# A change to a kernel

A Trainium2 kernel in raw Bass. Each change is traced through the code before it is run; then its result is given, and at the end why.

## The inputs

From the reference program:

~~~python
D_MODEL = 1024
BATCH = 1
SEQ = 256
DEPTH = 1
GLA_HEADS = 4
GLA_DK = 64
GLA_DV = 128
GLA_LOWRANK = 16
GLA_TAU = 16.0
GLA_CHUNK = 64
MOBA_HEADS = 8
MOBA_DH = 64
MOBA_BLOCK = 256
MOBA_TOPK = 3
MOBA_QCHUNK = 128
REL_BUCKETS = 32
REL_MAX_DIST = 128
MEM_LEN = 256
MEM_HEADS = 4
MEM_DH = 128
N_GROUPS = 4
EXPERTS_PER_GROUP = 8
N_EXPERTS = N_GROUPS * EXPERTS_PER_GROUP
TOPK_IN_GROUP = 2
D_EXPERT = 512
MOE_BLOCK = 128
EPS = 1e-6
GLA_QK = GLA_HEADS * GLA_DK
GLA_V = GLA_HEADS * GLA_DV
MOBA_W = MOBA_HEADS * MOBA_DH
MEM_W = MEM_HEADS * MEM_DH
IN_SPLITS = (GLA_QK, GLA_QK, GLA_V, GLA_V, GLA_LOWRANK, MOBA_W, MOBA_W, MOBA_W, D_MODEL, D_MODEL)
D_IN = sum(IN_SPLITS)
SPLIT_POINTS = tuple(sum(IN_SPLITS[:i + 1]) for i in range(len(IN_SPLITS) - 1))
DEPTH_2 = 2
DIFF_HEADS = 4
DIFF_HEAD_DIM = 64
DIFF_WIDTH = DIFF_HEADS * 2 * DIFF_HEAD_DIM
SB_HEADS = 8
SB_HEAD_DIM = 64
SB_WIDTH = SB_HEADS * SB_HEAD_DIM
IN_COLS = 3 * DIFF_WIDTH + 3 * SB_WIDTH + 2 * D_MODEL
def setup_inputs(seed=0):
    out = dict(first_inputs(seed))
    for name, value in second_inputs(seed + 1).items():
        if name != "x":
            out[name + "_2"] = value
    return out
def setup_inputs(seed=0):
    import zlib
    import numpy as np
    out = dict(_drawn_inputs(seed))
    spreads = {}
    factors = {'g_mem': 4.167,
     'g_cross': 3.888,
     'b_gate_2': 8.0,
     'diff_subln_2': 4.814,
     'norm_ffn_2': 3.074,
     'norm_final_2': 8.043,
     'g_moe': 3.242,
     'b_router_group': 8.0,
     'b_router_expert': 3.523}
    for name, (base, spread) in spreads.items():
        noise = np.random.default_rng([zlib.crc32(name.encode()), seed]).standard_normal(out[name].shape)
        drawn = base * np.exp(spread * noise) if base else spread * noise
        out[name] = __import__('jax').numpy.asarray(drawn.astype(out[name].dtype))
    for name, factor in factors.items():
        out[name] = (out[name] * factor).astype(out[name].dtype)
    return out
~~~

## The kernel

This version passes the check below. Parts that the changes do not touch are left out, as marked.

~~~python
import math
from contextlib import ExitStack
import concourse.bass as bass
import numpy as np
from concourse import mybir
F32 = mybir.dt.float32
F32R = mybir.dt.float32r
BF16 = mybir.dt.bfloat16
I32 = mybir.dt.int32
U32 = mybir.dt.uint32
ALU = mybir.AluOpType
ACT = mybir.ActivationFunctionType
AX = mybir.AxisListType.X
P = 128
T = 256
TB = T // P
D = 1024
KT = D // P
EPS = 1e-6
BIG = 1.0e30
# ... lines 21 to 27 stand in the diff
FT = FFN // P
RING = 6
LAYERS = 2
CA = dict(ident=(0, 128), later=(128, 128), earlier=(256, 128), ones=(384, 128), m64=(512, 64), iota=(576, 128),
          i100=(704, 8))
CA_W = 712
CB = dict(rope=(0, 128), cos=(128, 256), sin=(384, 256), causal=(640, 384), strict=(1024, 384))
CB_W = 1408
CC = dict(rev=(0, 128), buckets=(128, 384))
# ... lines 37 to 45 left out
def constants():
# ... lines 47 to 51 left out
    put(0, CA, "ident", np.eye(P))
# ... lines 53 to 56 left out
    put(0, CA, "iota", np.tile(np.arange(P) % SLOTS, (P, 1)))
# ... lines 58 to 83 left out
def group_plan():
# ... lines 85 to 103 left out
    for l in range(LAYERS):
# ... lines 105 to 107 left out
        for h in range(8):
# ... lines 109 to 112 left out
            s += [name for name, half in GATE_HALVES[h] if half == 0]
# ... lines 114 to 124 left out
    plan, use = {}, [0] * 8
    bank = 0
# ... lines 127 to 129 left out
        bank = (bank + 1) % 8
# ... lines 131 to 134 left out
    bank = 0
# ... lines 136 to 138 left out
        bank = (bank + 1) % 8
# ... lines 140 to 149 left out
RAW = 2
assert len(FIRST_CHUNKS) % RAW == 0 and len(LAYER_CHUNKS) % RAW == 0
MOE_USES = PAIRS
CHUNK = {}
# ... lines 154 to 165 left out
def build(nc, a, out):
    with ExitStack() as ctx:
        def sb(name, shape, dt=F32):
            return ctx.enter_context(nc.sbuf_tensor(name, shape, dt))
        def sem(name):
            return ctx.enter_context(nc.semaphore(name))
        tail = sb("tail", [P, 2048])
        xres = sb("xres", [P, KT, T])
        hn = sb("hn", [P, KT, T])
        hnr = sb("hnr", [P, 2, KT, T], F32R)
# ... lines 176 to 180 left out
        sm = sb("sm", [P, 96])
        cnt = sb("cnt", [P, 1], I32)
        with ExitStack() as over:
            G, SZ, KV, ring = (over.enter_context(nc.sbuf_tensor(n, [P, w], F32)) for n, w in (
                ("G", 6144),
                ("SZ", 4096),
                ("KV", 2048),
                ("ring", RING * 4096)))
            ring = ring[:, :].rearrange("p (s n) -> p s n", s=RING)
# ... lines 190 to 193 left out
        ps = [ctx.enter_context(nc.psum_tensor(f"bank{i}", [P, HALF], F32)) for i in range(8)]
        hankel_dram = nc.dram_tensor("hankel_rows", (8, 384), F32, kind="Internal").ap()
        def view(t, at, *dims):
            n = int(np.prod(dims))
            v = t[:, at:at + n]
            if len(dims) == 2:
                return v.rearrange("p (a b) -> p a b", b=dims[1])
            if len(dims) == 3:
                return v.rearrange("p (a b c) -> p a b c", b=dims[1], c=dims[2])
            return v
# ... lines 204 to 206 left out
        ident, later, earlier, ones, m64, iota, i100 = (const(ca, CA, n) for n in CA)
        rope, cosT, sinT, causal, strict = (const(cb, CB, n) for n in CB)
        eps_col = sm[:, 0:1]
# ... lines 210 to 212 left out
        wide = [ring[:, s, :].rearrange("p (k n) -> p k n", k=8) for s in range(RING)]
        tall = [ring[:, s, :].rearrange("p (k n) -> p k n", k=4) for s in range(RING)]
        tail_w = view(tail, 0, 2, 1024)
# ... lines 216 to 220 left out
        z_parts = (view(SKr, 2048, KT, T), view(SKr, 0, KT, T))
        hid_parts = (view(Gr, 0, FT, T), view(SKr, 0, FT, T))
        hid_raw = [view(TMP, 512 * i, 2, T) for i in range(3)]
# ... lines 224 to 226 left out
        x_tok = view(G, 4096, 2, 1024)
        mem_f, mem_n = view(SZ, 0, KT, T), view(G, 2048, KT, T)
        hankel = view(SZ, 2048, 8, T)
        rev, buckets, urow = G[:, 0:128], G[0:32, 128:512], G[0:8, 512:896]
        relb = G[0:32, 896:904]
        grows = G[0:NROWS, 1024:1152]
        bias = view(tail, 0, 8, T)
        kc, vc = view(KV, 0, 4, T), view(KV, 1024, TB, HALF)
        qg, kg, vg, rg = view(G, 0, 2, T), view(G, 512, 2, T), view(G, 1024, TB, HALF), view(G, 2048, 4, T)
        qm, km, vm = view(G, 3072, 4, T), view(G, 4096, 4, T), view(G, 5120, TB, HALF)
        og, om = view(G, 0, 4, T), qm
        walr, wau = view(cb, 0, KT, 16), cb[0:16, 128:384]
        wr, brow = view(cb, 384, KT, 36), cb[:, 672:708]
        alr = cb[0:16, 708:964]
        za, t1, bcum, dmid = (view(SZ, 512 * i, 2, T) for i in range(4))
        dlast = za
        ex = [view(SZ, 2048 + 512 * i, 2, T) for i in range(4)]
        att = [view(SZ, 1024 + 512 * i, HALF) for i in range(2)]
        states = view(SZ, 0, 3, 2, P)
        kdt = view(SQ, 0, TB, 2 * P)
        z1, z2 = view(SZ, 0, KT, T), view(SZ, 2048, KT, T)
        hsq, hroot = view(SQ, 0, 4, T), view(SQ, 1024, 4, T)
        prob = [TMP[:, 384 * i:384 * i + 384] for i in range(2)]
        probT = [TMP[:, 768 + 384 * i:768 + 384 * i + 384] for i in range(2)]
        stick = [TMP[:, 384 * i:384 * i + 384] for i in range(4)]
        qc, oc = view(G, 0, 4, T), view(G, 1024, 4, T)
# ... lines 253 to 264 stand in the diff
        rt = SZ[:, 3300:3600]
        lgT = SZ[0:36, 3600:3856]
        def small(at, n):
            return view(rt, at, TB, n)
        d4, e4, t4, oh4, eg = small(0, 4), small(8, 4), small(16, 4), small(24, 4), small(32, 32)
        ein, ein2, t8, oh1, oh2, w8, m8 = (small(96 + 16 * i, 8) for i in range(7))
        gm, rmin, m1, m2, dm, ex2, pg, w1, w2 = (small(208 + 2 * i, 1) for i in range(9))
        lam_s, lam_e, lam, subs = sm[:, 64:68], sm[:, 68:72], sm[:, 72:74], sm[:, 74:75]
        dq, dk, dv = view(G, 0, 4, T), view(G, 1024, 4, T), view(G, 2048, TB, HALF)
        bq, bk, bv = view(G, 3072, 4, T), view(G, 4096, 4, T), view(G, 5120, TB, HALF)
# ... lines 275 to 279 left out
        lamt = view(KV, 1536, LAYERS * 4, 64)
        y_out = view(G, 0, TB, D)
        bank_full = [sem(f"bank_full{i}") for i in range(8)]
        bank_free = [sem(f"bank_free{i}") for i in range(8)]
        slot_landed = [sem(f"slot_landed{i}") for i in range(RING)]
        over_landed = [sem(f"over_landed{i}") for i in range(RING)]
# ... lines 286 to 297 left out
        hsq_ready, og_ready, merged_ready = sem("hsq_ready"), sem("og_ready"), sem("merged_ready")
        logit_ready, exp_ready, prob_ready = sem("logit_ready"), sem("exp_ready"), sem("prob_ready")
        z_sig, rotated = sem("z_sigmoid"), sem("rotated")
        route_diff, route_exp, mask_ready, keys_ready, count_ready = (sem(n) for n in (
            "route_diff", "route_exp", "mask_ready", "keys_ready", "count_ready"))
        blank, passed, iota_moved = sem("blank"), sem("passed"), sem("iota_moved")
        sb_logs, sb_rem, sb_exp, sb_prob = (sem(n) for n in ("sb_logs", "sb_rem", "sb_exp", "sb_prob"))
        lam_sums, lam_exps, out_done = sem("lam_sums"), sem("lam_exps"), sem("out_done")
# ... lines 306 to 313 stand in the diff
            eng.wait_ge(bank_full[PLAN[name][0]], PLAN[name][1] + 1)
        def room(eng, name):
            if PLAN[name][1]:
                eng.wait_ge(bank_free[PLAN[name][0]], PLAN[name][1])
        def fin(ins, name):
            ins.then_inc(bank_full[PLAN[name][0]], 1)
        def emptied(eng, name):
            eng.wait_ge(bank_free[PLAN[name][0]], PLAN[name][1] + 1)
# ... lines 322 to 328 left out
        def landed(eng, name):
            slot, use = CHUNK[name]
            eng.wait_ge(slot_landed[slot], 32 * (use + 1))
        block = ctx.enter_context(nc.Block())
        @block.sync
        def _(sp):
# ... lines 335 to 342 left out
            def cols(w, at, n=HALF):
# ... lines 344 to 346 left out
            def fetch(slot, dst, src, k):
                h = k // 2
                sp.dma_start(dst[:, 0:h], src[:, 0:h]).then_inc(slot_landed[slot], 16)
                sp.dma_start(dst[:, h:k], src[:, h:k]).then_inc(slot_landed[slot], 16)
# ... lines 351 to 358 left out
            for i, (name, _) in enumerate(FIRST_CHUNKS):
                slot = i % RAW
                released(name)
                if name in offs:
                    fetch(slot, wide[slot], cols(w_in, offs[name]), 8)
                elif name in ("proj_gla", "proj_moba"):
                    fetch(slot, tall[slot], rows4(a["w_" + name][0]), 4)
                elif name in ("out0", "out1"):
                    fetch(slot, wide[slot], cols(a["w_out"][0], HALF * (name == "out1")), 8)
                elif name in ("ckv_k", "ckv_v"):
                    fetch(slot, wide[slot], cols(a["w_ckv"][0], HALF * (name == "ckv_v")), 8)
                elif name == "cq":
                    fetch(slot, wide[slot], cols(a["w_cq"][0], 0), 8)
                else:
                    fetch(slot, tall[slot], rows4(a["w_co"][0]), 4)
            def expert_pair(p, sems, before):
                for slot in ORDER:
                    w = (a["w_exp_down"], a["w_exp_gate"], a["w_exp_up"])[slot // 2][0]
                    k, dst = (8, wide[slot]) if slot >= 2 else (4, tall[slot])
                    src = w[2 * p + slot % 2].rearrange("(p k) n -> p k n", p=P)
                    before(slot)
                    h = k // 2
                    sp.dma_start(dst[:, 0:h], src[:, 0:h]).then_inc(sems[slot], 16)
                    sp.dma_start(dst[:, h:k], src[:, h:k]).then_inc(sems[slot], 16)
            def dense_used(slot):
# ... lines 384 to 390 stand in the diff
            for slot in range(RING):
                sp.wait_ge(m[uses[slot]], PAIRS)
            sp.wait_ge(count_ready, 1)
            most = sp.value_load(cnt[0:1, 0:1], min_val=0, max_val=T)
            with sp.If(most > SLOTS):
                o = moe_sems[1]
                expert_pair(0, over_landed, lambda slot: None)
                with sp.Fori(1, OVER_PASSES * PAIRS) as i:
                    expert_pair(i % PAIRS, over_landed, lambda slot: sp.wait_ge(o[uses[slot]], i))
                for slot in range(RING):
                    sp.wait_ge(o[uses[slot]], OVER_PASSES * PAIRS)
            for l in range(LAYERS):
                off2 = dict(dq=0, dk=512, dv=1024, sq=1536, sk=2048, sv=2560, ga0=3072, ga1=3584, gb0=4096, gb1=4608)
                for i, (name, _) in enumerate(LAYER_CHUNKS):
                    slot = i % RAW
                    if l or i >= RAW:
                        released(f"{name}.{l}")
                    if name in off2:
                        fetch(slot, wide[slot], cols(w_in2[l], off2[name]), 8)
                    elif name == "proj_diff":
                        fetch(slot, tall[slot], rows4(a["w_o_diff_2"][l]), 4)
                    elif name == "proj_sb":
                        fetch(slot, tall[slot], rows4(a["w_o_sb_2"][l]), 4)
                    elif name in ("out0", "out1"):
                        fetch(slot, wide[slot], cols(a["w_out_2"][l], HALF * (name == "out1")), 8)
                    elif name[:3] == "ffn":
                        j = int(name[3:])
                        w = a["w_ffn_in_2"][l]
                        for half in range(2):
                            sp.dma_start(wide[slot][:, :, 256 * half:256 * half + 256],
                                         cols(w, FFN * half + 256 * j, 256)).then_inc(slot_landed[slot], 16)
                    else:
                        fetch(slot, tall[slot], rows4(a["w_ffn_out_2"][l], 512 * int(name[4:])), 4)
# ... lines 424 to 426 left out
            for tb in range(TB):
                emptied(sp, f"yt{2 * tb}")
                emptied(sp, f"yt{2 * tb + 1}")
                sp.dma_start(out[0, tb * P:(tb + 1) * P, :], y_out[:, tb, :]).then_inc(out_done, 16)
            sp.wait_ge(out_done, 32)
        @block.gpsimd
        def _(pool):
# ... lines 434 to 437 left out
            pool.dma_start(hankel, bass.AP(hankel_dram.tensor, 0, [[1, P], [384, 8], [1, T]])).then_inc(hankel_in, 16)
            full(pool, "rank")
            pool.dma_start(cb[:, :], a["consts"][:, CA_W:CA_W + CB_W]).then_inc(cb_in, 16)
            pool.dma_start(lamt, bass.AP(a["diff_lambda_2"].tensor, 0, [[0, P], [1, LAYERS * 256]])
                           ).then_inc(lam_in, 16)
        @block.tensor
        def _(pe):
            mm, tr = nc.tensor.matmul, nc.tensor.transpose
            def linear_f(chunk, src, names, h_at):
                landed(pe, chunk)
                w = wide[CHUNK[chunk][0]]
                for j, name in enumerate(names):
                    room(pe, name)
                    for half in range(2):
                        mt = 2 * j + half
                        for k in range(KT):
                            if mt == 0:
                                pe.wait_ge(h_ready, h_at + k + 1)
                            m = mm(b(name)[:, T * half:T * half + T], w[:, k, P * mt:P * mt + P], src[:, k, :],
                                   start=k == 0, stop=k == KT - 1)
# ... lines 458 to 462 left out
            def split_tile(chunk, src, name, mt, fresh=None):
                half = mt % 2
                if half == 0:
                    room(pe, name)
                for k in range(KT):
# ... lines 468 to 470 left out
                    for i, (ws, xs) in enumerate(PASSES):
                        m = mm(b(name)[:, T * half:T * half + T], part(chunk, ws)[:, k, P * mt:P * mt + P], src[xs][:, k, :],
                               start=k == 0 and i == 0, stop=k == KT - 1 and i == 2)
                if half:
# ... lines 475 to 484 left out
            def split_t(chunk, names):
                for tb, name in enumerate(names):
                    room(pe, name)
                    for k in range(KT):
                        ready(chunk, k)
                        for i, (xs, ws) in enumerate(PASSES):
                            m = mm(b(name)[:, :], hn_parts[xs][:, k, P * tb:P * tb + P], part(chunk, ws)[:, k, :],
                                   start=k == 0 and i == 0, stop=k == KT - 1 and i == 2)
                    fin(m, name)
            def linear_t(chunk, src, names):
                landed(pe, chunk)
                w = wide[CHUNK[chunk][0]]
# ... lines 497 to 501 left out
            def norm_sum(name):
                n = NORMS.index(name)
                room(pe, name)
                sqv = view(SQ, 0, KT, T)
                for k in range(KT):
                    if k % 2 == 0:
                        pe.wait_ge(sq_ready, 4 * n + k // 2 + 1)
                    m = mm(b(name)[:, 0:T], ones, sqv[:, k, :], start=k == 0, stop=k == KT - 1)
                fin(m, name)
            def to_features(src, names, skip_room=False):
                for j, name in enumerate(names):
                    room(pe, name)
                    for kk in range(2):
                        for tb in range(TB):
                            m = tr(b(name)[:, kk * T + tb * P:kk * T + tb * P + P],
                                   src[:, tb, (2 * j + kk) * P:(2 * j + kk + 1) * P], ident)
# ... lines 518 to 520 left out
            m = tr(b("gains")[:, 0:NROWS], grows, ident[0:NROWS, 0:NROWS])
# ... lines 522 to 542 left out
            for k in range(KT):
                m = mm(b("alr")[0:16, 0:T], walr[:, k, :], hn[:, k, :], start=k == 0, stop=k == KT - 1)
# ... lines 545 to 561 left out
            def causal_turn(name, p):
                room(pe, name)
                tr(b(name)[:, 0:P], p[:, 0:P], ident)
                tr(b(name)[:, P:T], p[:, P:T], ident)
                m = tr(b(name)[:, T:T + P], p[:, T:T + P], ident)
# ... lines 567 to 574 left out
            for tb in range(TB):
                for t in range(2):
                    m = tr(b("kt")[:, T * tb + P * t:T * tb + P * t + P], ex[2][:, t, P * tb:P * tb + P], ident)
# ... lines 578 to 609 left out
            for par, name in ((0, "oe"), (1, "oo")):
                room(pe, name)
                r = 64 * par
                for h in range(4):
                    for tb in range(TB):
# ... lines 615 to 654 left out
            def merge_out(sfx, chunks, o_first, wait_first, o_second, wait_second, n):
                for chunk, o, names, wait in ((chunks[0], o_first, "pa", wait_first), (chunks[1], o_second, "pb", wait_second)):
                    wait()
                    landed(pe, chunk)
                    w = tall[CHUNK[chunk][0]]
                    for j in range(4):
                        name = f"{names}{j}{sfx}"
                        room(pe, name)
                        for half in range(2):
                            for k in range(4):
                                m = mm(b(name)[:, T * half:T * half + T], w[:, k, P * (2 * j + half):P * (2 * j + half) + P],
# ... lines 666 to 673 left out
            def cross_scores(h):
                room(pe, f"cs{h}")
                for tb in range(TB):
# ... lines 677 to 684 left out
            def cross_turn(h):
# ... lines 686 to 688 left out
                for kb in range(2):
                    for tb in range(TB):
                        m = tr(b(name)[:, T * kb + P * tb:T * kb + P * tb + P], cprob[h][:, tb, P * kb:P * kb + P], ident)
# ... lines 692 to 709 left out
            w = tall[CHUNK["co"][0]]
            for j in range(4):
                name = f"cw{j}"
                room(pe, name)
                for half in range(2):
                    for k in range(4):
                        m = mm(b(name)[:, T * half:T * half + T], w[:, k, P * (2 * j + half):P * (2 * j + half) + P],
# ... lines 717 to 721 left out
            for k in range(KT):
                pe.wait_ge(h_ready, 24 + k + 1)
                m = mm(b("routeT")[0:36, 0:T], wr[:, k, :], hn[:, k, :], start=k == 0, stop=k == KT - 1)
# ... lines 725 to 727 left out
            for tb in range(TB):
                m = tr(b("route")[:, 36 * tb:36 * tb + 36], lgT[:, P * tb:P * tb + P], ident[0:36, 0:36])
            fin(m, "route")
            for j in range(4):
                name = f"ht{j}"
                room(pe, name)
                for kk in range(4):
                    m = tr(b(name)[:, P * kk:P * kk + P], hn[:, 4 * (j % 2) + kk, P * (j // 2):P * (j // 2) + P], ident)
# ... lines 736 to 742 left out
            m = mm(b("rank")[:, 64:96], ones, msk[:, 1, :], start=False, stop=True)
            fin(m, "rank")
            for bank in range(8):
                pe.wait_ge(bank_free[bank], BEFORE_EXPERTS[bank])
            pe.wait_ge(blank, 1)
            for i in range(4):
                mm(ps[4 + i][:, :], zero[0:P, 0:P], zero[:, P:P + HALF], start=True, stop=False, skip_group_check=True)
            def gather(s, n):
# ... lines 751 to 811 stand in the diff
                o = moe_sems[1]
                with pe.Fori(0, OVER_PASSES) as q:
                    pe.wait_ge(blank, q + 2)
                    gather(o, q * (PAIRS + 1))
# ... lines 816 to 826 stand in the diff
            for i in range(4):
                emptied(pe, f"acc{i}")
            to_features(acc_sb, [f"at{j}" for j in range(4)])
            norm_sum("n_final")
            for l in range(LAYERS):
                x = f".{l}"
                norm_sum("n_attn" + x)
                split_f("dq" + x, z_parts, ["dq0" + x, "dq1" + x], (xg_split, 4 * l))
# ... lines 835 to 845 left out
                def diff_scores(h):
                    for i in range(2):
                        causal_scores(f"{('ds', 'de')[i]}{h}{x}", dq, dk, 2 * h + i)
# ... lines 849 to 900 left out
                for h in range(8):
# ... lines 902 to 906 left out
                    for name, half in GATE_HALVES[h]:
                        j = int(name[2])
                        split_tile(f"{name[:2]}{j // 2}{x}", hn_parts, name + x, 2 * (j % 2) + half)
# ... lines 910 to 919 left out
                for c in range(5):
                    for kk in range(4):
                        f = 4 * c + kk
                        ready(f"down{c}{x}", kk, 4)
                        if f % 2 == 0:
                            pe.wait_ge(hid_split, 11 * l + f // 2 + 1)
                        for mt in range(8):
                            for i, (ws, xs) in enumerate(PASSES):
                                m = mm(b(f"fo{mt // 2}{x}")[:, T * (mt % 2):T * (mt % 2) + T],
                                       part(f"down{c}{x}", ws)[:, kk, P * mt:P * mt + P], hid_parts[xs][:, f, :],
# ... lines 930 to 933 left out
                for mt in range(8):
                    for kk in range(2):
                        m = mm(b(f"fo{mt // 2}{x}")[:, T * (mt % 2):T * (mt % 2) + T], tail_w[:, kk, P * mt:P * mt + P],
                               hid_raw[10 % 3][:, kk, :], start=False, stop=kk == 1, skip_group_check=True)
# ... lines 938 to 940 left out
            for j in (0, 2, 1, 3):
                name = f"yt{j}"
                room(pe, name)
                for kk in range(4):
                    pe.wait_ge(h_ready, 8 * NORMS.index("n_last") + 4 * (j % 2) + kk + 1)
                    m = tr(b(name)[:, P * kk:P * kk + P], hn[:, 4 * (j % 2) + kk, P * (j // 2):P * (j // 2) + P], ident)
                fin(m, name)
        @block.scalar
        def _(act):
            A = nc.scalar.activation
# ... lines 951 to 959 left out
            act.dma_start(brow[:, 0:4], bass.AP(a["b_router_group"].tensor, 0, [[0, P], [1, 4]])).then_inc(router_in, 16)
            act.dma_start(brow[:, 4:36], bass.AP(a["b_router_expert"].tensor, 0, [[0, P], [1, 32]])).then_inc(router_in, 16)
            act.wait_ge(eps_ready, 1)
            def take(name, dst, scale=1.0, func=ACT.Copy):
# ... lines 964 to 966 left out
                freed(A(dst, src, func, scale=scale), name)
            def take_permuted(name, dst, k, part_of):
                n = HALF // k
                full(act, name)
                freed(A(dst.rearrange("t (k p) -> t p k", k=k)[:, n * part_of:n * part_of + n, :],
                        b(name)[:, :].rearrange("t (p k) -> t p k", k=k), ACT.Copy), name)
            def two(t, j):
                return t[:, 2 * j:2 * j + 2, :]
            def norm_squares(name, src, made=None, beside=None):
                for j in range(4):
# ... lines 977 to 980 left out
                    A(two(view(SQ, 0, KT, T), j), two(src, j), ACT.Square).then_inc(sq_ready, 1)
                    if beside:
                        beside(j)
            def norm_root(name):
# ... lines 985 to 987 left out
                freed(A(ffn_root if name.startswith("n_ffn") else root, b(name)[:, 0:T], ACT.Sqrt, bias=eps_col, scale=1.0 / D), name)
            def head_roots(names):
                for i, name in enumerate(names):
                    full(act, name)
                    freed(A(hroot[:, 2 * i:2 * i + 2, :], b(name)[:, :].rearrange("p (a b) -> p a b", b=T), ACT.Sqrt,
# ... lines 993 to 995 left out
            def high(chunk, halves=(0, 1)):
# ... lines 997 to 1002 left out
                for i in halves:
                    A(parts[:, 2 * (r % 2), 2048 * i:2048 * i + 2048], ring[:, CHUNK[chunk][0], 2048 * i:2048 * i + 2048],
                      ACT.Copy).then_inc(high_made, 1)
            def hn_highs(name, tiles=range(4)):
                for j in tiles:
                    act.wait_ge(h_ready, 8 * NORMS.index(name) + 2 * j + 2)
                    A(two(hn_parts[0], j), two(hn, j), ACT.Copy).then_inc(hn_high, 1)
            def z_highs(n):
                for j in range(4):
                    act.wait_ge(merged_ready, 4 * n + j + 1)
                    A(two(z_parts[0], j), two(z1, j), ACT.Copy).then_inc(z_high, 1)
# ... lines 1014 to 1031 left out
            link(A(t1, za, ACT.Abs))
            link(A(t1, t1, ACT.Exp, scale=-1.0))
            A(t1, t1, ACT.Ln, bias=1.0).then_inc(gla_softplus, 1)
            take("r0", two(rg, 0), func=ACT.Silu)
            take("r1", two(rg, 1), func=ACT.Silu)
# ... lines 1037 to 1041 left out
            for i, (src, scale) in enumerate(((dmid, 1), (dmid, -1), (dlast, -1), (bcum, 1))):
                A(ex[i], src, ACT.Exp, scale=scale / 16.0).then_inc(gla_exps, 1)
            def nm(i, j):
                return sm[:, 4 + 8 * (i % 2) + j:5 + 8 * (i % 2) + j]
            def sums(i, j):
                return sm[:, 20 + 8 * (i % 2) + j:21 + 8 * (i % 2) + j]
            def causal_exp(i, bufs):
                act.wait_ge(logit_ready, i + 1)
                for j, p in enumerate(bufs):
                    A(p[:, 0:P], p[:, 0:P], ACT.Exp, bias=nm(i, 2 * j), accum_out=sums(i, 2 * j))
                    last = A(p[:, P:384], p[:, P:384], ACT.Exp, bias=nm(i, 2 * j + 1), accum_out=sums(i, 2 * j + 1))
                last.then_inc(exp_ready, 1)
            def take_turned(name, i):
                full(act, name)
                freed(A(probT[i % 2], b(name)[:, 0:384], ACT.Copy), name)
# ... lines 1057 to 1078 left out
            def sigmoids(names):
                for z, name in ((z1, names[0]), (z2, names[1])):
                    emptied(act, name)
                    A(z, z, ACT.Sigmoid).then_inc(z_sig, 1)
# ... lines 1083 to 1088 left out
            def cross_exp(h):
# ... lines 1090 to 1092 left out
                for tb in range(TB):
                    last = A(cprob[h][:, tb, :], b(f"cs{h}")[:, T * tb:T * tb + T], ACT.Exp, bias=nm(i, tb),
# ... lines 1095 to 1099 left out
                    cross_exp(h + 1)
                take(f"ct{h}", cprobT[h % 2])
            norm_squares("n_moe", xres, [f"cw{j}" for j in range(4)])
            norm_root("n_moe")
            act.wait_ge(route_diff, 1)
            A(e4, d4, ACT.Exp).then_inc(route_exp, 1)
            act.wait_ge(route_diff, 2)
            A(ex2, dm, ACT.Exp).then_inc(route_exp, 1)
            for j in range(4):
# ... lines 1109 to 1123 stand in the diff
                act_pair(s, p, p)
            act.wait_ge(count_ready, 1)
            most = act.value_load(cnt[0:1, 0:1], min_val=0, max_val=T)
            with act.If(most > SLOTS):
                o = moe_sems[1]
                with act.Fori(0, OVER_PASSES) as q:
                    take_gather(o, q * (PAIRS + 1))
                    with act.Fori(0, PAIRS) as p:
                        act_pair(o, q * PAIRS + p, q * (PAIRS + 1) + p)
            for i in range(2):
                take(f"acc{i}", acc_sb[:, 0, HALF * i:HALF * i + HALF])
# ... lines 1135 to 1137 left out
            for l in range(LAYERS):
                x = f".{l}"
                def xg_highs(j):
                    act.wait_ge(xg_ready, 8 * l + 2 * j + 2)
                    A(two(z_parts[0], j), two(hn, j), ACT.Copy).then_inc(xg_high, 1)
# ... lines 1143 to 1149 left out
                if l == 0:
                    act.wait_ge(lam_sums, 1)
                    A(lam_e, lam_s, ACT.Exp).then_inc(lam_exps, 1)
# ... lines 1153 to 1158 left out
                def sb_exps(h):
                    for i in (h, h + 1):
                        full(act, f"bz{i}{x}")
                        last = A(stick[i % 4], b(f"bz{i}{x}")[:, 0:384], ACT.Abs, scale=64 ** -0.5)
                    link(last)
                    for i in (h, h + 1):
                        last = A(stick[i % 4], stick[i % 4], ACT.Exp, scale=-1.0)
                    link(last)
                def sb_softplus(h):
                    for i in (h, h + 1):
                        A(stick[i % 4], stick[i % 4], ACT.Ln, bias=1.0).then_inc(sb_logs, 1)
                def sb_weights(h):
                    emptied(act, f"ba{h}{x}")
                    A(stick[h % 4], lbeta[h % 2], ACT.Exp).then_inc(sb_exp, 1)
                def gates(names, z, g0, row):
                    for j, name in enumerate(names):
                        full(act, name)
                        for half in range(2):
                            last = A(z[:, 2 * (g0 + j) + half, :], b(name)[:, T * half:T * half + T], ACT.Identity,
                                     bias=gain("b_gate_2", 16 * l + row + 2 * (g0 + j) + half))
# ... lines 1179 to 1202 left out
                for h in range(8):
# ... lines 1204 to 1209 left out
                    for name, half in GATE_HALVES[h]:
                        if half:
# ... lines 1212 to 1228 left out
                for j in range(11):
                    emptied(act, f"fg{j}{x}")
                    A(hid_raw[j % 3], hid_raw[j % 3], ACT.Silu).then_inc(hid_silu, 1)
                    act.wait_ge(hid_scaled, 11 * l + j + 1)
                    A(two(hid_parts[0], j), hid_raw[j % 3], ACT.Copy).then_inc(hid_high, 1)
# ... lines 1234 to 1238 left out
            for j in range(2):
                take(f"yt{j}", y_out[:, 0, HALF * j:HALF * j + HALF])
        @block.vector
        def _(dve):
# ... lines 1243 to 1262 left out
            def norm_apply(name, src, dst, row, at=0):
                emptied(dve, name)
                link(v.reciprocal(root, root))
                for k in range(KT):
# ... lines 1267 to 1277 left out
            def over_tiles(t):
                return t.rearrange("p (a c) -> p a c", a=1).to_broadcast([P, 2, T])
# ... lines 1280 to 1321 left out
            v.tensor_tensor(chunks(dmid), chunks(bcum), chunks(bcum)[:, :, 31:32].to_broadcast([P, 8, 64]), ALU.subtract)
            v.tensor_tensor(chunks(dlast), chunks(bcum), chunks(bcum)[:, :, 63:64].to_broadcast([P, 8, 64]), ALU.subtract).then_inc(gla_diffs, 1)
# ... lines 1324 to 1333 left out
            decay = sm[:, 52:60].rearrange("p (a n) -> p a n", n=4)
# ... lines 1335 to 1339 left out
            def nm(i, j, n=1):
                return sm[:, 4 + 8 * (i % 2) + j:4 + n + 8 * (i % 2) + j]
            def sums(i, j, n=1):
                return sm[:, 20 + 8 * (i % 2) + j:20 + n + 8 * (i % 2) + j]
            def recs(i, j, n=1):
                return sm[:, 36 + 8 * (i % 2) + j:36 + n + 8 * (i % 2) + j]
# ... lines 1346 to 1365 left out
            for i, name in enumerate(("ae", "ao")):
                full(dve, name)
                mask = m64.bitcast(U32).rearrange("p (a c) -> p a c", a=1).to_broadcast([P, 8, 64])
# ... lines 1369 to 1478 left out
            for h in range(4):
# ... lines 1480 to 1482 left out
                for tb in range(TB):
# ... lines 1484 to 1499 left out
            freed(v.tensor_tensor(lg, b("route")[:, 0:72].rearrange("p (a c) -> p a c", c=36),
                                  brow.rearrange("p (a c) -> p a c", a=1).to_broadcast([P, TB, 36]), ALU.add), "route")
            emptied(dve, "route")
            def bc(t, n):
                return t.to_broadcast([P, TB, n])
            def first_of(dst, value, top, n, t):
                link(v.tensor_tensor(t, value, bc(top, n), ALU.is_equal))
                link(v.tensor_scalar(t, t, -100.0, None, ALU.mult))
                link(v.tensor_tensor(t, t, i100[:, 0:n].rearrange("p (a c) -> p a c", a=1).to_broadcast([P, TB, n]), ALU.add))
                link(v.tensor_reduce(rmin, t, AX, ALU.min))
                link(v.tensor_tensor(dst, t, bc(rmin, n), ALU.is_equal))
# ... lines 1511 to 1514 left out
            for tb in range(TB):
                last = v.tensor_tensor(eg[:, tb, :].rearrange("p (g e) -> p g e", g=4),
                                       lg[:, tb, 4:36].rearrange("p (g e) -> p g e", g=4),
                                       oh4[:, tb, :].rearrange("p (g a) -> p g a", a=1).to_broadcast([P, 4, 8]), ALU.mult)
            link(last)
            for tb in range(TB):
# ... lines 1521 to 1534 left out
            link(v.tensor_tensor(t8, oh1, bc(w1, 8), ALU.mult))
            link(v.tensor_tensor(w8, oh2, bc(w2, 8), ALU.mult))
            link(v.tensor_tensor(w8, w8, t8, ALU.add))
            link(v.tensor_tensor(m8, oh1, oh2, ALU.add))
            for dst, s8, s_done in ((wgt, w8, None), (msk, m8, mask_ready)):
                for tb in range(TB):
                    last = v.tensor_tensor(dst[:, tb, :].rearrange("p (g e) -> p g e", g=4),
                                           oh4[:, tb, :].rearrange("p (g a) -> p g a", a=1).to_broadcast([P, 4, 8]),
                                           s8[:, tb, :].rearrange("p (a e) -> p a e", a=1).to_broadcast([P, 4, 8]), ALU.mult)
# ... lines 1544 to 1551 stand in the diff
            full(dve, "rank")
            dve.wait_ge(mask_ready, 1)
            v.scalar_tensor_tensor(key[:, :, 0:NE], b("rank")[:, 0:64].rearrange("p (a c) -> p a c", c=NE), 1.0, msk,
                                   ALU.add, ALU.mult)
            link(v.reduce_max(gm[:, 0, :], b("rank")[:, 64:96], AX))
            freed(v.tensor_copy(cnt[:, :], gm[:, 0, :]), "rank")
            emptied(dve, "rank")
            v.tensor_scalar(key, key, -1.0, None, ALU.add).then_inc(count_ready, 1)
            dve.wait_ge(count_ready, 1)
# ... lines 1561 to 1604 stand in the diff
                take(f"acc{2 + i}", acc_sb[:, 1, HALF * i:HALF * i + HALF])
            residual([f"at{j}" for j in range(4)])
            for j in range(4):
                emptied(dve, f"at{j}")
            norm_apply("n_final", xres, xres, "g_final")
            dve.wait_ge(h_ready, 8 * NORMS.index("n_final") + 8)
            dve.wait_ge(lam_in, 16)
            lp = lamt.rearrange("p (a b) c -> p a b c", b=2)
            link(v.tensor_tensor(lamt[:, 0:8:2, :], lamt[:, 0:8:2, :], lamt[:, 1:8:2, :], ALU.mult))
            v.reduce_sum(lam_s, lamt[:, 0:8:2, :], AX).then_inc(lam_sums, 1)
            for l in range(LAYERS):
# ... lines 1616 to 1650 left out
                for j, (t, name) in enumerate(((dq, "rq0"), (dq, "rq1"), (dk, "rk0"), (dk, "rk1"))):
# ... lines 1652 to 1654 left out
                    freed(v.tensor_tensor(tmp, src_of(name + x, tmp), sinT.rearrange("p (a b) -> p a b", a=1).to_broadcast([P, 2, T]), ALU.mult), name + x)
                    link(v.tensor_tensor(tt, tt, cosT.rearrange("p (a b) -> p a b", a=1).to_broadcast([P, 2, T]), ALU.mult))
# ... lines 1657 to 1661 left out
                def diff_logits(h):
                    for j, (p, name) in enumerate(((p1[h % 2], f"ds{h}{x}"), (p2[h % 2], f"de{h}{x}"))):
# ... lines 1664 to 1768 left out
            for j in range(2, 4):
                take(f"yt{j}", y_out[:, 1, HALF * (j % 2):HALF * (j % 2) + HALF])
# ... lines 1771 to 1775 left out
def kernel(**inputs):
# ... lines 1777 to 1786 left out
    out = nc.dram_tensor("out_0", (1, T, D), F32, kind="ExternalOutput").ap()
# ... lines 1788 to 1790 left out
~~~

## The check

Each version is built for the chip and then run in the instruction-level simulator with its race detector on. The run must end, and the outputs must be finite and agree with the reference within bounds. A version can fail by a data race, a semaphore race, a deadlock, NaN or inf, wrong values, a read of memory that it has not written, or a refusal by the build. The simulator fills memory that was never written with NaN and refuses most reads of bytes that still belong to an earlier tile.

## Change 1, to the kernel above

~~~diff
--- before.py
+++ after.py
@@ -21,7 +21,7 @@
 HALF = 512
 NE = 32
 PAIRS = NE // 2
-SLOTS = 64
+SLOTS = 32
 OVER_PASSES = T // SLOTS - 1
 KEYS = NE + 2
 FFN = 2816
@@ -253,12 +253,12 @@
         cprob = [view(G, at, TB, T) for at in (2048, 2560, 4096, 4608)]
         cprobT = [view(G, 3072 + 512 * i, HALF) for i in range(2)]
         htok = view(G, 0, TB, D)
-        xe = view(G, 2048, KT, P)
-        y = G[:, 3072:4096]
+        xe = view(G, 2048, KT, 2 * SLOTS)
+        y = G[:, 3072:3072 + HALF]
         acc_sb = view(G, 4096, TB, D)
-        sel, selw = view(SZ, 0, TB, P), view(SZ, 256, TB, P)
+        sel, selw = view(SZ, 0, TB, 2 * SLOTS), view(SZ, 256, TB, P)
         selT = SZ[:, 512:768]
-        gsil, hid, hidT = SZ[:, 768:1280], SZ[:, 1280:1792], view(SZ, 1792, 4, P)
+        gu, gsil, hidT = SZ[:, 768:1280], view(SZ, 1280, 4, 2 * SLOTS), view(SZ, 1792, 4, 2 * SLOTS)
         key, wgt, msk = view(SZ, 2304, TB, KEYS), view(SZ, 2372, TB, NE), view(SZ, 2436, TB, NE)
         lg = view(SZ, 2500, TB, 36)
         zero = SZ[:, 2600:2920].bitcast(BF16)
@@ -306,8 +306,8 @@
         moe_sems = []
         for tag in ("", "over_"):
             moe_sems.append({n: sem(tag + n) for n in (
-                "gate_done", "up_done", "gather_done", "hidT_done", "selT_done", "y0_done", "y1_done",
-                "silu_made", "hid_made", "sel_made", "selw_made", "xe_a", "xe_d", "hidT_out", "selT_out", "y0_out", "y1_out")})
+                "gu_done", "gather_done", "guT_done", "selT_done", "y_done",
+                "gu_a", "gu_d", "silu_made", "sel_made", "selw_made", "xe_out", "hidT_out", "selT_out", "y_out")})
         def b(name):
             return ps[PLAN[name][0]]
         def full(eng, name):
@@ -384,7 +384,7 @@
                 used(sp, ("cq", "co", "out0", "out0", "out1", "out1")[slot])
             ORDER = (2, 3, 4, 5, 0, 1)
             m = moe_sems[0]
-            uses = ("y1_done", "y1_done", "gate_done", "gate_done", "up_done", "up_done")
+            uses = ("y_done", "y_done", "gu_done", "gu_done", "gu_done", "gu_done")
             expert_pair(0, slot_landed, dense_used)
             with sp.Fori(1, PAIRS) as p:
                 expert_pair(p, slot_landed, lambda slot: sp.wait_ge(m[uses[slot]], p))
@@ -751,61 +751,54 @@
                 pe.wait_ge(s["sel_made"], 4 * n + 4)
                 for k in range(KT):
                     for tb in range(TB):
-                        m = mm(ps[2 + k // 4][:, P * (k % 4):P * (k % 4) + P], htok[:, tb, P * k:P * k + P], sel[:, tb, :],
+                        m = mm(ps[2][:, 2 * SLOTS * k:2 * SLOTS * (k + 1)], htok[:, tb, P * k:P * k + P], sel[:, tb, :],
                                start=tb == 0, stop=tb == TB - 1)
                 m.then_inc(s["gather_done"], 1)
             def combine():
                 for tb in range(TB):
                     for half in range(2):
-                        m = mm(ps[4 + 2 * tb + half][:, :], selT[:, P * tb:P * tb + P], y[:, HALF * half:HALF * half + HALF],
+                        r = 64 * half
+                        m = mm(ps[4 + 2 * tb + half][:, :], selT[r:r + 64, P * tb:P * tb + P], y[r:r + 64, :],
                                start=False, stop=False, skip_group_check=True)
                 return m
             def pair(s, sl, n, g, lb):
-                for up in range(2):
-                    if up == 0:
-                        pe.wait_ge(s["xe_a"], g + 1)
-                        pe.wait_ge(s["xe_d"], g + 1)
-                        pe.wait_ge(s["y0_out"], n + 1)
-                    else:
-                        pe.wait_ge(s["y1_out"], n + 1)
-                    pe.wait_ge(sl[2 + 2 * up], n * 32 + 32)
-                    pe.wait_ge(sl[3 + 2 * up], n * 32 + 32)
-                    for k in range(KT):
-                        mm(ps[up][0:64, :], xe[:, k, 0:64], wide[2 + 2 * up][:, k, :], start=k == 0, stop=k == KT - 1)
-                        m = mm(ps[up][64:128, :], xe[:, k, 64:128], wide[3 + 2 * up][:, k, :], start=k == 0, stop=k == KT - 1)
-                    m.then_inc(s[("gate_done", "up_done")[up]], 1)
+                pe.wait_ge(s["xe_out"], g + 1)
+                for slot in range(2, RING):
+                    pe.wait_ge(sl[slot], n * 32 + 32)
+                for k in range(KT):
+                    for c in range(4):
+                        m = mm(ps[0][SLOTS * c:SLOTS * (c + 1), :], xe[:, k, SLOTS * (c % 2):SLOTS * (c % 2 + 1)],
+                               wide[2 + c][:, k, :], start=k == 0, stop=k == KT - 1)
+                m.then_inc(s["gu_done"], 1)
+                pe.wait_ge(s["y_out"], n + 1)
                 combine()
                 gather(s, g + 1)
-                pe.wait_ge(s["hid_made"], n + 1)
-                for kk in range(4):
-                    m = tr(ps[0][:, P * kk:P * kk + P], hid[:, P * kk:P * kk + P], ident)
-                m.then_inc(s["hidT_done"], 1)
                 pe.wait_ge(s["selw_made"], 4 * n + 4)
                 for tb in range(TB):
-                    m = tr(ps[1][:, P * tb:P * tb + P], selw[:, tb, :], ident)
+                    m = tr(ps[3][:, P * tb:P * tb + P], selw[:, tb, :], ident)
                 m.then_inc(s["selT_done"], 1)
+                pe.wait_ge(s["gu_a"], n + 1)
+                pe.wait_ge(s["gu_d"], n + 1)
+                for kk in range(4):
+                    m = tr(ps[1][:, P * kk:P * kk + P], gu[:, P * kk:P * kk + P], ident)
+                m.then_inc(s["guT_done"], 1)
                 pe.wait_ge(sl[0], n * 32 + (lb + 32))
                 pe.wait_ge(sl[1], n * 32 + (lb + 32))
-                for half in range(2):
-                    if half == 0:
-                        pe.wait_ge(s["hidT_out"], n + 1)
-                    else:
-                        pe.wait_ge(s["selT_out"], n + 1)
-                    for kk in range(4):
-                        mm(ps[half][0:64, :], hidT[:, kk, 0:64], tall[0][:, kk, HALF * half:HALF * half + HALF],
-                           start=kk == 0, stop=kk == 3)
-                        m = mm(ps[half][64:128, :], hidT[:, kk, 64:128], tall[1][:, kk, HALF * half:HALF * half + HALF],
-                               start=kk == 0, stop=kk == 3)
-                    m.then_inc(s[("y0_done", "y1_done")[half]], 1)
+                pe.wait_ge(s["selT_out"], n + 1)
+                pe.wait_ge(s["hidT_out"], n + 1)
+                for kk in range(4):
+                    for c in range(4):
+                        half, e = c // 2, c % 2
+                        m = mm(ps[3][SLOTS * c:SLOTS * (c + 1), :], hidT[:, kk, SLOTS * e:SLOTS * (e + 1)],
+                               tall[e][:, kk, HALF * half:HALF * half + HALF], start=kk == 0, stop=kk == 3)
+                m.then_inc(s["y_done"], 1)
             s = moe_sems[0]
             gather(s, 0)
             with pe.Fori(0, PAIRS) as p:
                 pair(s, slot_landed, p, p, 32 * (len(FIRST_CHUNKS) // RAW))
-            pe.wait_ge(s["y0_out"], PAIRS + 1)
-            pe.wait_ge(s["y1_out"], PAIRS + 1)
+            pe.wait_ge(s["y_out"], PAIRS + 1)
             combine().then_inc(passed, 1)
-            pe.wait_ge(s["xe_a"], PAIRS + 1)
-            pe.wait_ge(s["xe_d"], PAIRS + 1)
+            pe.wait_ge(s["xe_out"], PAIRS + 1)
             pe.wait_ge(count_ready, 1)
             most = pe.value_load(cnt[0:1, 0:1], min_val=0, max_val=T)
             with pe.If(most > SLOTS):
@@ -816,11 +809,9 @@
                     with pe.Fori(0, PAIRS) as p:
                         n = q * PAIRS + p
                         pair(o, over_landed, n, q * (PAIRS + 1) + p, 0)
-                    pe.wait_ge(o["y0_out"], q * PAIRS + (PAIRS + 1))
-                    pe.wait_ge(o["y1_out"], q * PAIRS + (PAIRS + 1))
+                    pe.wait_ge(o["y_out"], q * PAIRS + (PAIRS + 1))
                     combine().then_inc(passed, 1)
-                    pe.wait_ge(o["xe_a"], (q + 1) * (PAIRS + 1))
-                    pe.wait_ge(o["xe_d"], (q + 1) * (PAIRS + 1))
+                    pe.wait_ge(o["xe_out"], (q + 1) * (PAIRS + 1))
             for i in range(4):
                 m = mm(ps[4 + i][:, :], zero[0:P, 0:P], zero[:, P:P + HALF], start=False, stop=True, skip_group_check=True)
                 fin(m, f"acc{i}")
@@ -1109,15 +1100,16 @@
                 take_permuted(f"ht{j}", htok[:, j // 2, :], 8, j % 2)
             def take_gather(s, g):
                 act.wait_ge(s["gather_done"], g + 1)
-                A(xe[:, 4:8, :], ps[3][:, :].rearrange("p (a b) -> p a b", b=P), ACT.Copy).then_inc(s["xe_a"], 1)
+                A(xe, ps[2][:, :].rearrange("p (a b) -> p a b", b=2 * SLOTS), ACT.Copy).then_inc(s["xe_out"], 1)
             def act_pair(s, n, g):
-                act.wait_ge(s["gate_done"], n + 1)
-                A(gsil, ps[0][:, :], ACT.Silu).then_inc(s["silu_made"], 1)
+                act.wait_ge(s["gu_done"], n + 1)
+                A(gu[0:64, :].rearrange("s (k p) -> s p k", k=4), ps[0][0:64, :].rearrange("s (p k) -> s p k", k=4),
+                  ACT.Copy).then_inc(s["gu_a"], 1)
                 take_gather(s, g + 1)
-                act.wait_ge(s["hidT_done"], n + 1)
-                A(hidT, ps[0][:, :].rearrange("p (a b) -> p a b", b=P), ACT.Copy).then_inc(s["hidT_out"], 1)
-                act.wait_ge(s["y0_done"], n + 1)
-                A(y[:, 0:HALF], ps[0][:, :], ACT.Copy).then_inc(s["y0_out"], 1)
+                act.wait_ge(s["guT_done"], n + 1)
+                A(gsil, ps[1][:, :].rearrange("p (k u s) -> p k u s", k=4, u=2)[:, :, 0, :], ACT.Silu).then_inc(s["silu_made"], 1)
+                act.wait_ge(s["y_done"], n + 1)
+                A(y, ps[3][:, :], ACT.Copy).then_inc(s["y_out"], 1)
             s = moe_sems[0]
             take_gather(s, 0)
             with act.Fori(0, PAIRS) as p:
@@ -1544,8 +1536,7 @@
                 if s_done is not None:
                     last.then_inc(s_done, 1)
             v.memset(SZ[:, 2600:2920], 0.0)
-            v.memset(y[:, 0:HALF], 0.0).then_inc(moe_sems[0]["y0_out"], 1)
-            v.memset(y[:, HALF:D], 0.0).then_inc(moe_sems[0]["y1_out"], 1)
+            v.memset(y, 0.0).then_inc(moe_sems[0]["y_out"], 1)
             v.memset(selT, 0.0).then_inc(blank, 1)
             v.memset(key, 0.0).then_inc(keys_ready, 1)
             dve.wait_ge(keys_ready, 1)
@@ -1561,44 +1552,40 @@
             def select(s, e):
                 for tb in range(TB):
                     for j in range(2):
-                        v.tensor_scalar(sel[:, tb, 64 * j:64 * j + 64], iota[:, 0:64], key[:, tb, bass.ds(e + j, 1)], None,
+                        v.tensor_scalar(sel[:, tb, SLOTS * j:SLOTS * (j + 1)], iota[:, 0:SLOTS], key[:, tb, bass.ds(e + j, 1)], None,
                                         ALU.is_equal).then_inc(s["sel_made"], 1)
-            def take_gather(s, g):
-                dve.wait_ge(s["gather_done"], g + 1)
-                v.tensor_copy(xe[:, 0:4, :], ps[2][:, :].rearrange("p (a b) -> p a b", b=P)).then_inc(s["xe_d"], 1)
             def dve_pair(s, n, g, p):
+                twice = iota[:, 0:SLOTS].rearrange("p (a i) -> p a i", a=1).to_broadcast([P, 2, SLOTS])
+                for tb in range(TB):
+                    for j in range(2):
+                        v.tensor_scalar(selw[:, tb, :].rearrange("p (h e i) -> p e h i", h=2, e=2)[:, j], twice,
+                                        key[:, tb, bass.ds(2 * p + j, 1)], wgt[:, tb, bass.ds(2 * p + j, 1)],
+                                        ALU.is_equal, ALU.mult).then_inc(s["selw_made"], 1)
                 dve.wait_ge(s["gather_done"], g + 1)
                 select(s, 2 * p + 2)
-                dve.wait_ge(s["up_done"], n + 1)
+                dve.wait_ge(s["gu_done"], n + 1)
+                v.tensor_copy(gu[64:128, :].rearrange("s (k p) -> s p k", k=4),
+                              ps[0][64:128, :].rearrange("s (p k) -> s p k", k=4)).then_inc(s["gu_d"], 1)
+                dve.wait_ge(s["selT_done"], n + 1)
+                v.tensor_copy(selT, ps[3][:, 0:T]).then_inc(s["selT_out"], 1)
+                dve.wait_ge(s["guT_done"], n + 1)
                 dve.wait_ge(s["silu_made"], n + 1)
-                v.tensor_tensor(hid.rearrange("s (k p) -> s p k", k=4), ps[1][:, :].rearrange("s (p k) -> s p k", k=4),
-                                gsil.rearrange("s (p k) -> s p k", k=4), ALU.mult).then_inc(s["hid_made"], 1)
-                for tb in range(TB):
-                    for j in range(2):
-                        v.tensor_scalar(selw[:, tb, 64 * j:64 * j + 64], iota[:, 0:64], key[:, tb, bass.ds(2 * p + j, 1)],
-                                        wgt[:, tb, bass.ds(2 * p + j, 1)], ALU.is_equal, ALU.mult).then_inc(s["selw_made"], 1)
-                take_gather(s, g + 1)
-                dve.wait_ge(s["selT_done"], n + 1)
-                v.tensor_copy(selT, ps[1][:, 0:T]).then_inc(s["selT_out"], 1)
-                dve.wait_ge(s["y1_done"], n + 1)
-                v.tensor_copy(y[:, HALF:D], ps[1][:, :]).then_inc(s["y1_out"], 1)
+                v.tensor_tensor(hidT, ps[1][:, :].rearrange("p (k u s) -> p k u s", k=4, u=2)[:, :, 1, :], gsil,
+                                ALU.mult).then_inc(s["hidT_out"], 1)
             s = moe_sems[0]
             select(s, 0)
-            take_gather(s, 0)
             with dve.Fori(0, PAIRS) as p:
                 dve_pair(s, p, p, p)
             most = dve.value_load(cnt[0:1, 0:1], min_val=0, max_val=T)
             with dve.If(most > SLOTS):
                 o = moe_sems[1]
-                v.memset(sm[:, 1:2], 0.0).then_inc(o["y0_out"], 1)
-                v.memset(sm[:, 2:3], 0.0).then_inc(o["y1_out"], 1)
+                v.memset(sm[:, 1:2], 0.0).then_inc(o["y_out"], 1)
                 with dve.Fori(0, OVER_PASSES) as q:
                     dve.wait_ge(passed, q + 1)
                     v.memset(selT, 0.0).then_inc(blank, 1)
                     v.tensor_scalar(iota, iota, float(SLOTS), None, ALU.add).then_inc(iota_moved, 1)
                     dve.wait_ge(iota_moved, q + 1)
                     select(o, 0)
-                    take_gather(o, q * (PAIRS + 1))
                     with dve.Fori(0, PAIRS) as p:
                         dve_pair(o, q * PAIRS + p, q * (PAIRS + 1) + p, p)
             for i in range(2):
~~~

### Trace

1. Hunks in order.
 - `SLOTS` 64→32, so `OVER_PASSES` is 7 and `iota` repeats every 32.
 - Views: `xe` is G 2048:2560, `y` G 3072:3584, `sel` SZ 0:128, `selw` 256:512, `gu` 768:1280, `gsil` 1280:1536, `hidT` 1792:2048.
 - Semaphores: 14 names per set instead of 17.
 - SP: `uses` become `y_done` and `gu_done`.
 - PE: gather goes into bank 2, gate and up into bank 0, `gu` transposes into bank 1, `selw` transposes and y into bank 3. Combine runs with 64 rows per half.
 - PE tails wait `y_out` and `xe_out`.
 - ACT copies all of `xe`, half of `gu`, makes `gsil`, copies `y`.
 - DVE has one `y` memset. `selw` moves to the top of the pair, and DVE copies the other half of `gu` and makes `hidT`.

2. Gather. `ps[2][:, 2 * SLOTS * k:...]` spans 64 columns for each of 8 k, 512 in all, exactly one bank. `htok` stays the stationary 128 columns and `sel[:, tb, :]` is 64 moving columns. Each k group is closed before the next `start`, so clearing the bank's bits costs nothing, because no group is left half summed. ACT reads bank 2 as [128, 8, 64] into `xe` of the same shape. Shapes agree.

3. Gate and up. For c=0..3 the weights are `wide[2]`, `wide[3]`, `wide[4]`, `wide[5]`. `expert_pair` loads gate into slots 2 and 3 and up into 4 and 5, with the expert from `slot % 2`. The tokens are `xe[:, k, 32*(c%2):...]`, so rows 0:32 are gate e0, 32:64 gate e1, 64:96 up e0, 96:128 up e1. Are four open groups in one bank safe? The Trainium skill's PSUM page clears bits per bank × 32-partition quadrant, and each group owns one quadrant. Is output partition 96 legal? The TensorE page allows column tiles at 0/32/64/96. All use K=128, so no two row tiles meet in this bank.

4. Copy to `gu`. Element `gu[s, 128k+p]` receives column `4p+k`. ACT takes partitions 0:64 and DVE 64:128 of bank 0, possibly together. The PSUM page lets two engines use different quadrants of one bank at once. PE rewrites bank 0 only in the next pair, after `gu_a` and `gu_d`. No collision.

5. Transpose. `ps[1]` column is 128kk + s with s = 64u+32e+i. The view `(k u s)` with k=4, u=2 gives s=64: u=0 gate, u=1 up. `gsil` and `hidT` are both [128,4,64]. Silu before or after a permutation gives the same values. DVE reads one PSUM input and one SBUF input, which is legal. Can ACT and DVE read bank 1 together? DVE waits `silu_made` n+1 first, so they are serial.

6. Down. Contraction index is 4p+kk, matching the `"(p k) n -> p k n"` load of `tall`. c=0,1 give columns 0:512 of experts 0 and 1, while c=2,3 give columns 512:1024. So y row is 64·half+32·e+i.

7. `selw` and combine. `"p (h e i) -> p e h i"` indexed `[:, j]` is [128,2,32]; `twice` is [128,2,32]. Both h copies hold expert j's weighted one-hot, so transposed row 64h+32e+i meets the same y row. `selT[r:r+64]` and `y[r:r+64]` both start at 0 or at 64. Do different row tiles share a bank? Banks 4 and 6 always use row start 0, banks 5 and 7 always 64. No bank sees two row tiles in flight. The accumulators were opened by the zero matmuls, and `start=False` adds.

8. `selw` now precedes every wait in the pair. Could pair n overwrite it while PE transposes pair n-1's? DVE in pair n-1 executed `dve.wait_ge(s["selT_done"], n + 1)`, which follows those transposes. At the first pair, key is ordered by `dve.wait_ge(count_ready, 1)`, and `wgt` was written before `msk` on the same queue, with `mask_ready` waited since. SZ 256:512 itself lies beside `selT`, which was already cleared unconditionally; some of the earlier readers are in unprinted lines.

9. Run pair 0. PE: `xe_out`≥1 from ACT's gather 0; slots ≥32; `gu_done`=1; `y_out`≥1 from the memset; combine of zeros; `gather(s,1)` needs `sel_made` 8. DVE has 4 from `select(s,0)` and adds 4 after `gather_done`≥1, with no dependence on `gu_done`. `selw_made` 4 is met. ACT sets `gu_a` and DVE sets `gu_d`. PE transposes, ACT makes silu, DVE copies `selT` then `hidT`, PE does y, ACT makes `y_out` 2. ACT's gather wait of 2 is met by PE's gather, which precedes the PE's wait on `gu_a`. No cycle.

10. Pair 7: `sel_made` needs 36 and DVE has 4·9=36; `y_out`≥8 has 1+7. Pair 15: select of keys 32,33 stays within `KEYS`=34. Afterwards `xe_out`≥17 is met by 1+16, `y_out`≥17 likewise.

11. Buffer reuse. Bank 1: PE waited `hidT_out` n before pair n-1's y. Bank 2: `xe_out` g+1 before gather g+1. Bank 3: transposes are after `y_out` n+1, y matmuls after `selT_out`. `xe` rewrite needs `gather_done` g+2, issued after the gate/up matmuls, and matmuls complete in program order. `gu` rewrite follows `gu_done`, later than the old transposes. `gsil` rewrite follows `guT_done` n+1, itself behind `hidT_out` n. `y` and `selT` rewrites follow `y_done` and `selT_done`, both behind combine.

12. Weights. Slots 2 to 5 reload for p at `gu_done`≥p, slots 0 and 1 at `y_done`≥p. The only readers are the matmuls before those increments. The wait 32n+32 (plus `lb` for 0,1) still counts two DMAs of 16.

13. Overflow. Seven passes shift `iota` by 32, covering ranks 32..255. `y_out` gets 1 from the `sm` memset; pass q waits q·16+n forms, ending q·16+17. Gather numbers step 17 per pass: `sel_made` 68q+4 matches. The `selT` memset waits `passed` q+1, after the last combine. At each pass start `y` holds finite old values against a zero `selT`. Did dropping the `sm[:, 2:3]` memset remove a needed increment? Only `y1_out` used it, and that name is gone from all printed waits.

14. Later use of banks 0 to 3. The last ACT and DVE readers are covered by PE's `gu_a`, `gu_d`, `hidT_out`, `xe_out` and final `y_out` waits. Every semaphore name used stands in the new list.

15. Weighing: no fault was found. The riskiest access is the four-quadrant group in bank 0 with start partition 96 and the split ACT/DVE read, closed by the per-quadrant rule and by `pe.wait_ge(s["gu_a"], n + 1)` with its `gu_d` twin. The remaining doubt is a builder rule on partition 96 or an unprinted use of SZ. The forecast is a pass.

Verdict before the run: it passes the check (chance of passing: 87 in 100).

### Result

The version passed the check. It also gave the right result on a Trainium2 chip.

## Why change 1 passed

A near version failed with a data race:

~~~text
PsumBankConflict: PSUM bank conflict (core 0): Activation READ(bank0) and the earlier DVE READ(bank0) both use PSUM bank 0, partitions 0-31, and nothing orders them: the earlier instruction is DVE instruction #291 and engine Activation is only synchronized with DVE instructions through #282.
Prior Instruction I-10645 : DVE TensorCopy wait:S[gu_done]>=R[DVE_tmp_10613] out=[dt.float32@SZ_set+832:[[4096, 128], [1, 64], [128, 4]]] in=[dt.float32@bank0_set+256:[[512, 128], [1, 256]]]  update:S[gu_d]++1
[cut]
~~~

From that version to this one:

~~~diff
--- before.py
+++ after.py
@@ -1104,5 +1104,5 @@
             def act_pair(s, n, g):
                 act.wait_ge(s["gu_done"], n + 1)
-                A(gu.rearrange("s (k p) -> s p k", k=4)[:, 0:64, :], ps[0][:, 0:256].rearrange("s (p k) -> s p k", k=4),
+                A(gu[0:64, :].rearrange("s (k p) -> s p k", k=4), ps[0][0:64, :].rearrange("s (p k) -> s p k", k=4),
                   ACT.Copy).then_inc(s["gu_a"], 1)
                 take_gather(s, g + 1)
@@ -1565,6 +1565,6 @@
                 select(s, 2 * p + 2)
                 dve.wait_ge(s["gu_done"], n + 1)
-                v.tensor_copy(gu.rearrange("s (k p) -> s p k", k=4)[:, 64:128, :],
-                              ps[0][:, 256:512].rearrange("s (p k) -> s p k", k=4)).then_inc(s["gu_d"], 1)
+                v.tensor_copy(gu[64:128, :].rearrange("s (k p) -> s p k", k=4),
+                              ps[0][64:128, :].rearrange("s (p k) -> s p k", k=4)).then_inc(s["gu_d"], 1)
                 dve.wait_ge(s["selT_done"], n + 1)
                 v.tensor_copy(selT, ps[3][:, 0:T]).then_inc(s["selT_out"], 1)
~~~

The place most likely to break is bank 0 after `m.then_inc(s["gu_done"], 1)`. Both ACT and DVE are released by `gu_done` alone, and nothing orders one against the other. The passing version splits their reads by partition: ACT takes `ps[0][0:64, :]` and DVE takes `ps[0][64:128, :]`, so they touch different 32-partition quadrants. The matmuls fit that split, because `ps[0][SLOTS * c:SLOTS * (c + 1), :]` puts the gates in rows 0:64 and the ups in 64:128. PE then waits for both `gu_a` and `gu_d` before it goes on towards the next write of bank 0.

The near version split the columns instead: ACT read `ps[0][:, 0:256]` and DVE read `ps[0][:, 256:512]`, each over all partitions. The message names exactly that: the prior `I-10645` reads `bank0_set+256` over 128 partitions and increments `gu_d`. The Activation read of bank0 is not printed in full, but it is likely the `gu_a` copy.

The deciding rule is on the Trainium skill's PSUM page, and the message agrees: two engines, reads included, must be ordered within one bank × quadrant, and disjoint columns do not help. That page measured the error and wrong data for such reads on trn2; the near version on a chip is not run.

The trace in hindsight. The forecast was right. Step 4 decided it: it named the possibly simultaneous reads and closed them by the quadrant rule, which is what the near version broke. Step 7 is false where it says "banks 5 and 7 always 64": the opening and closing zero matmuls, `mm(ps[4 + i][:, :], zero[0:P, 0:P], ...)`, write those banks with rows 0:128, start 0. They use 128 rows and the combines 64, so the two are not row tiles of one tiling mode: the premise of the row-tile argument fails, but its conclusion that nothing conflicts there stands. Step 8 left some of the earlier readers of SZ 256:512 to unprinted lines. The pass settles for the simulator, and the chip result supports, the doubts of step 15: a start at partition 96 and the unprinted use of SZ. The other recounts hold: 14 names against 17, `sel_made` 36 at pair 7, and 68q+4 in the overflow passes.

To carry over. When one PSUM bank's evacuation is shared between ACT and DVE under the same semaphore and nothing orders the two reads, check that the reads are split by 32-partition quadrant and not by column, and that the writer waits for both.
